# A change to a kernel

A Trainium2 kernel in raw Bass. Each change is traced through the code before it is run; then its result is given, and at the end why.

## The inputs

From the reference program:

~~~python
D_MODEL = 1024
BATCH = 1
SEQ = 256
DEPTH = 1
DEC_BATCH = 1
DEC_SEQ = 1024
PAST_LEN = 128
GRID_W = 64
NA_HEADS = 8
NA_HEAD_DIM = 64
NA_WIDTH = NA_HEADS * NA_HEAD_DIM
NA_KH_MAX = 8
NA_KW = 16
HG_HEADS = 4
HG_HEAD_DIM = 128
HG_WIDTH = HG_HEADS * HG_HEAD_DIM
HG_CHUNK = 64
N_EXPERTS = 16
EC_FACTOR = 2
D_FF = 2 * D_MODEL
IN_WIDTH = 3 * NA_WIDTH + 5 * HG_WIDTH + 2 * D_MODEL
ALPHA = (2 * DEPTH) ** 0.25
BETA = (8 * DEPTH) ** -0.25
LN_EPS = 1e-5
RMS_EPS = 1e-6
NEG_BIG = -1e30
F_MIN = 1e-30
kernel_name = 'hybrid_na_hgrn2_ec_encoder'
_drawn_inputs = setup_inputs
def setup_inputs(seed: int = 0) -> dict:
    key = jax.random.key(seed)
    ks = jax.random.split(key, 21)
    nrm = lambda k, shape, s: jax.random.normal(k, shape, jnp.float32) * s
    return {
        'x_prompt': nrm(ks[0], (BATCH, SEQ, D_MODEL), 1.0),
        'x_sample': nrm(ks[1], (DEC_BATCH, DEC_SEQ, D_MODEL), 1.0),
        'ln_in_g': 1.0 + nrm(ks[2], (D_MODEL,), 0.02),
        'ln_in_b': nrm(ks[3], (D_MODEL,), 0.02),
        'w_in': nrm(ks[4], (DEPTH, D_MODEL, IN_WIDTH), D_MODEL ** -0.5),
        'na_rpb': nrm(ks[5], (DEPTH, NA_HEADS, 2 * NA_KH_MAX - 1, 2 * NA_KW - 1), 0.1),
        'hg_lb_fwd': nrm(ks[6], (DEPTH, HG_WIDTH), 0.1),
        'hg_lb_bwd': nrm(ks[7], (DEPTH, HG_WIDTH), 0.1),
        'hg_norm_g': 1.0 + nrm(ks[8], (DEPTH, HG_WIDTH), 0.02),
        'w_branch_na': nrm(ks[9], (DEPTH, NA_WIDTH, D_MODEL), NA_WIDTH ** -0.5),
        'w_branch_hg': nrm(ks[10], (DEPTH, HG_WIDTH, D_MODEL), HG_WIDTH ** -0.5),
        'w_out': nrm(ks[11], (DEPTH, D_MODEL, D_MODEL), BETA * D_MODEL ** -0.5),
        'ln1_g': 1.0 + nrm(ks[12], (DEPTH, D_MODEL), 0.02),
        'ln1_b': nrm(ks[13], (DEPTH, D_MODEL), 0.02),
        'w_router': nrm(ks[14], (DEPTH, D_MODEL, N_EXPERTS), D_MODEL ** -0.5),
        'w_gate_e': nrm(ks[15], (DEPTH, N_EXPERTS, D_MODEL, D_FF), D_MODEL ** -0.5),
        'w_up_e': nrm(ks[16], (DEPTH, N_EXPERTS, D_MODEL, D_FF), D_MODEL ** -0.5),
        'w_down_e': nrm(ks[17], (DEPTH, N_EXPERTS, D_FF, D_MODEL), BETA * D_FF ** -0.5),
        'ln2_g': 1.0 + nrm(ks[18], (DEPTH, D_MODEL), 0.02),
        'ln2_b': nrm(ks[19], (DEPTH, D_MODEL), 0.02),
    }
def setup_inputs(seed=0):
    import zlib
    import numpy as np
    out = dict(_drawn_inputs(seed))
    spreads = {}
    factors = {'ln_in_b': 2.685,
     'na_rpb': 8.0,
     'hg_norm_g': 8.0,
     'ln1_g': 2.685,
     'ln2_g': 8.401,
     'ln2_b': 8.245,
     'ln1_b': 3.423}
    for name, (base, spread) in spreads.items():
        noise = np.random.default_rng([zlib.crc32(name.encode()), seed]).standard_normal(out[name].shape)
        drawn = base * np.exp(spread * noise) if base else spread * noise
        out[name] = __import__('jax').numpy.asarray(drawn.astype(out[name].dtype))
    for name, factor in factors.items():
        out[name] = (out[name] * factor).astype(out[name].dtype)
    return out
~~~

## The kernel

This version passes the check below. Parts that the changes do not touch are left out, as marked.

~~~python
import math
from contextlib import ExitStack
import concourse.bass as bass
from concourse import mybir
F32 = mybir.dt.float32
F32R = mybir.dt.float32r
I32 = mybir.dt.int32
U32 = mybir.dt.uint32
U8 = mybir.dt.uint8
ACT = mybir.ActivationFunctionType
ALU = mybir.AluOpType
AX = mybir.AxisListType
P = 128
D = 1024
KD = D // P
SEQS = ((0, 256), (256, 1024))
T = 1280
NT = T // P
GRID_W = 64
NA_HEADS, NA_DIM = 8, 64
KH, KW = 8, 16
HG_HEADS = 4
NAW = NA_HEADS * NA_DIM
HGW = HG_HEADS * P
IN_W = 3 * NAW + 5 * HGW + 2 * D
COL_Q, COL_K, COL_V = 0, NAW, 2 * NAW
COL_HQ, COL_ZF, COL_ZB, COL_I, COL_G = (3 * NAW + n * HGW for n in range(5))
COL_GATE = 3 * NAW + 5 * HGW
NE = 16
CAPS = (2 * 256 // NE, 2 * 1024 // NE)
TOK = CAPS[0] + CAPS[1]
FF = 2 * D
# ... lines 33 to 39 left out
class Steps:
    def __init__(self, per):
        self.per, self.base, self.n = per, 0, 0
    def round(self, r):
        assert self.n in (0, self.per), (self.n, self.per)
# ... lines 45 to 48 left out
class Stage:
# ... lines 50 to 53 left out
    def sb(self, name, shape, dt=F32):
        return self.ctx.enter_context(self.nc.sbuf_tensor(f"{self.name}_{name}", shape, dt))
    def ps(self, name, shape, dt=F32):
        return self.ctx.enter_context(self.nc.psum_tensor(f"{self.name}_{name}", shape, dt))
    def sem(self, name):
        self.semaphores.append(self.nc.alloc_semaphore(f"{self.name}_{name}"))
        return self.semaphores[-1]
    def sems(self, name, n):
        return [self.sem(f"{name}{i}") for i in range(n)]
    def release(self):
        if self.semaphores:
            self.nc.clear_and_free_semaphores(self.semaphores)
            self.nc.all_engine_barrier()
# ... lines 67 to 84 stand in the diff
    with ExitStack() as ctx:
        s = Stage(nc, ctx, "const")
        zeroed, made = s.sem("zeroed"), s.sem("made")
# ... lines 88 to 95 left out
def stage_norm_in(nc, ident, x, g, b, xln, xT_hi, xT_lo):
    with ExitStack() as ctx:
        s = Stage(nc, ctx, "ln0")
        x_in = s.sb("x_in", [P, 2, D])
        y = s.sb("y", [P, 2, D])
        g_all, b_all = s.sb("g_all", [P, D]), s.sb("b_all", [P, D])
        stats, mv = s.sb("stats", [P, 2, 6]), s.sb("mv", [P, 2])
        rstd, veps, minus_half = s.sb("rstd", [P, 1]), s.sb("veps", [P, 1]), s.sb("mhalf", [P, 1])
        tp = [s.ps(f"tp{u}", [P, D]) for u in range(2)]
        consts_in = s.sem("consts_in")
        x_ready, x_read = s.sems("x_ready", 2), s.sems("x_read", 2)
        half_made, var_eps = s.sem("half_made"), s.sem("var_eps")
        var_ready, rstd_ready = s.sem("var_ready"), s.sem("rstd_ready")
        chain, y_ready = s.sem("chain"), s.sems("y_ready", 2)
        y_stored, y_turned = s.sems("y_stored", 2), s.sems("y_turned", 2)
        hi_done, lo_done = s.sem("hi_done"), s.sems("lo_done", 2)
        with nc.Block() as block:
            @block.sync
            def _(sp):
                sp.dma_start(g_all[:], rows_of(g, D)).then_inc(consts_in, 16)
                sp.dma_start(b_all[:], rows_of(b, D)).then_inc(consts_in, 16)
                with sp.Fori(0, NT // 2) as i:
                    for u in range(2):
                        sp.wait_ge(x_read[u], i)
                        sp.dma_start(x_in[:, u, :], x[bass.ds((2 * i + u) * P, P), :]).then_inc(x_ready[u], 16)
            @block.vector
            def _(dve):
                dve.wait_ge(consts_in, 32)
                step = Steps(8)
                with dve.Fori(0, NT // 2) as i:
                    step.round(i)
                    for u in range(2):
# ... lines 128 to 140 left out
                        nc.vector.tensor_scalar(y[:, u, :], x_in[:, u, :], mv[:, 0:1], rstd[:], ALU.subtract,
                                                ALU.mult).then_inc(x_read[u], 1)
                        dve.wait_ge(x_read[u], i + 1)
                        nc.vector.tensor_tensor(y[:, u, :], y[:, u, :], g_all[:], ALU.mult).then_inc(chain, 1)
                        dve.wait_ge(chain, step.next())
                        nc.vector.tensor_tensor(y[:, u, :], y[:, u, :], b_all[:], ALU.add).then_inc(y_ready[u], 1)
# ... lines 147 to 157 left out
            def _(pool):
                nc.gpsimd.memset(minus_half[:], -0.5).then_inc(half_made, 1)
                pool.wait_ge(half_made, 1)
                with pool.Fori(0, NT // 2) as i:
                    for u in range(2):
                        t = 2 * i + u
                        count = held(pool, t + 1)
                        pool.wait_ge(half_made, 1)
                        pool.wait_ge(var_ready, count)
                        nc.gpsimd.tensor_scalar(veps[:], mv[:, 1:2], LN_EPS, None, ALU.add).then_inc(var_eps, 1)
# ... lines 168 to 170 left out
                        pool.wait_ge(half_made, 1)
                        pool.wait_ge(y_ready[u], count)
                        pool.dma_start(xln[bass.ds(t * P, P), :], y[:, u, :]).then_inc(y_stored[u], 16)
                for u in range(2):
                    pool.wait_ge(y_stored[u], 16 * (NT // 2))
# ... lines 176 to 196 left out
def stage_project(nc, w_in, h, xT_hi, xT_lo, bias_on_pool):
    NB = 5
    with ExitStack() as ctx:
# ... lines 200 to 206 left out
        copied, stored = s.sems("copied", NB), s.sems("stored", NB)
        w_view = w_in.rearrange("(k p) n -> p k n", p=P)
        with nc.Block() as block:
# ... lines 210 to 221 left out
            def _(act):
                def split(j, u, uses):
                    act.wait_ge(slab_done[u], uses)
                    for v in range(2):
                        act.wait_ge(w_ready[v], 16 * j + 16)
                        nc.scalar.activation(w_hi[:, u, 4 * v:4 * v + 4, :], raw[:, v], ACT.Copy)\
                          .then_inc(hi_done[v], 1)
# ... lines 229 to 250 left out
            def _(dve):
                def split(j, u):
                    for v in range(2):
                        dve.wait_ge(hi_done[v], j + 1)
                        nc.vector.tensor_tensor(w_lo[:, u, 4 * v:4 * v + 4, :], raw[:, v],
                                                w_hi[:, u, 4 * v:4 * v + 4, :].bitcast(F32), ALU.subtract)\
                          .then_inc(lo_done[v], 1)
# ... lines 258 to 296 left out
def attention_items():
    items = []
    for first, tokens in SEQS:
        rows = tokens // GRID_W
# ... lines 301 to 319 left out
def bias_tables(nc, padded, table, sems):
    loaded, masked = sems
    W = 2 * GRID_W - 1
    def on_pool(pool):
# ... lines 324 to 332 left out
        for half in range(2):
            rows = table[half * GRID_W:(half + 1) * GRID_W].rearrange("p h n c -> p (h n) c")
# ... lines 335 to 345 left out
def stage_attention(nc, ident, h, table, aT):
# ... lines 347 to 352 left out
    with ExitStack() as ctx:
# ... lines 354 to 364 left out
        loaded, stored, slot_done = s.sems("loaded", 2), s.sems("stored", 2), s.sems("slot_done", 2)
# ... lines 366 to 372 left out
        with nc.Block() as block:
# ... lines 374 to 393 left out
            def _(pe):
# ... lines 395 to 404 left out
                def turn(g, n):
# ... lines 406 to 446 left out
            def _(dve):
# ... lines 448 to 465 left out
                def norm(g, n):
# ... lines 467 to 530 left out
def stage_recurrence(nc, ident, h, lb_fwd, lb_bwd, o):
# ... lines 532 to 535 left out
    R = 2 + LEVELS
    NL = 1 + LEVELS
    with ExitStack() as ctx:
# ... lines 539 to 549 left out
        S = s.sb("S", [P, 2, NT, P])
# ... lines 551 to 597 left out
        with nc.Block() as block:
# ... lines 599 to 742 left out
            def _(dve):
                SETUP = 6 + 3 * LEVELS
                step = Steps(SETUP)
# ... lines 746 to 760 left out
                dve.wait_ge(chain, step.next())
                for n in range(LEVELS):
                    m = P >> (n + 1)
                    nc.vector.tensor_scalar(below[:], xor_i[:], 2.0 * m, None, ALU.is_lt).then_inc(chain, 1)
                    dve.wait_ge(chain, step.next())
                    nc.vector.scalar_tensor_tensor(mask[:, n, :], xor_i[:], float(m), below[:], ALU.is_ge, ALU.mult)\
                      .then_inc(chain, 1)
                    dve.wait_ge(chain, step.next())
# ... lines 769 to 777 left out
                with dve.Fori(0, HG_HEADS) as hd:
# ... lines 779 to 781 left out
                    for n, (a, count) in enumerate(CHUNK_GROUPS):
                        dve.wait_ge(sg_done, hd * NG + n + 1)
# ... lines 784 to 786 left out
                    for d in range(2):
                        dve.wait_ge(z_read, hd * 2 * NG + NG * (d + 1))
                        one_less, low = omlb[:, d, bass.ds(hd, 1)], lb[:, d, bass.ds(hd, 1)]
                        nc.vector.tensor_scalar(k[:, d], k[:, d], one_less, None, ALU.mult).then_inc(chain, 1)
                        count_of.next()
                        nc.vector.tensor_scalar(f[:, d], f[:, d], one_less, low, ALU.mult, ALU.add).then_inc(chain, 1)
# ... lines 793 to 804 left out
                    def differences(r):
                        if r >= 2:
                            wait_slot(dve, hd, r)
                            to, a, b = exponents(r)[3]
                            nc.vector.tensor_tensor(to, a, b, ALU.subtract).then_inc(dve_d, 1)
                    def weights(r):
# ... lines 811 to 813 left out
                        if r < 2:
                            nc.vector.tensor_tensor(y, y, k[:, r], ALU.mult).then_inc(w_ready, 1)
                            return
                        m = P >> (r - 1)
                        for side in range(2):
                            part = halves(chunked(y), m, side)
                            last = nc.vector.tensor_tensor(part, part, halves(chunked(k[:, side]), m, side), ALU.mult)
                        last.then_inc(w_ready, 1)
                    def gather(n):
                        for g, (a, count) in enumerate(CHUNK_GROUPS):
# ... lines 824 to 829 left out
                            else:
                                products = held(dve, (hd * NL + n) * NG + g + 1)
                                before = held(dve, (hd * NL + n - 1) * NG + g + 1)
# ... lines 833 to 837 left out
                    def states():
                        dve.wait_ge(dec_done, hd + 1)
                        steps = 0
                        for n, (d, a, count) in enumerate(ki_groups):
                            dve.wait_ge(ds_mm, hd * 2 * NG + n + 1)
                            order = list(range(a, a + count))
                            for c in order if d == 0 else reversed(order):
# ... lines 845 to 848 left out
                                add = sp_ps[n % 2][:, (c - a) * P:(c - a + 1) * P]
                                if c in (starts, ends)[d]:
                                    nc.vector.tensor_copy(S[:, d, to, :], add).then_inc(s_made, 1)
                                else:
                                    nc.vector.scalar_tensor_tensor(S[:, d, to, :], S[:, d, c, :], decay[:, d, c:c + 1],
                                                                   add, ALU.mult, ALU.add).then_inc(s_made, 1)
# ... lines 855 to 868 left out
def stage_mix(nc, ident, h, aT, o, norm_g, w_na, w_hg, mix):
    KB = NAW // P
    with ExitStack() as ctx:
        s = Stage(nc, ctx, "mix")
        wraw = s.sb("wraw", [P, KB, D])
        w_hi, w_lo = s.sb("w_hi", [P, 2, KB, D], F32R), s.sb("w_lo", [P, 2, KB, D], F32R)
        a_in, o_in, g_in = s.sb("a_in", [P, 2, KB, P]), s.sb("o_in", [P, 2, HGW]), s.sb("g_in", [P, 2, HGW])
# ... lines 876 to 895 stand in the diff
                for b, w in enumerate((w_na, w_hg)):
                    sp.wait_ge(w_lo_done, b)
                    sp.dma_start(wraw[:], w.rearrange("(k p) n -> p k n", p=P)).then_inc(w_in, 16)
                    if b == 0:
# ... lines 900 to 926 stand in the diff
                pool.wait_ge(norm_in, 16)
                pool.wait_ge(half_made, 1)
                def prepare(t, u, r):
                    pool.wait_ge(sg_done, t + 1)
                    nc.gpsimd.tensor_tensor(gg[:, u], g_in[:, u], sg[:, u], ALU.mult).then_inc(gg_half, 1)
                    pool.wait_ge(gg_half, t + 1)
                    nc.gpsimd.tensor_tensor(gg[:, u], gg[:, u], norm_all[:], ALU.mult).then_inc(gg_done, 1)
                    count = held(pool, t + 1)
                    pool.wait_ge(half_made, 1)
                    pool.wait_ge(ss_done, count)
                    nc.gpsimd.tensor_scalar(ss[:, u], ss[:, u], 1.0 / P, RMS_EPS, ALU.mult, ALU.add)\
                      .then_inc(var_done, 1)
                    pool.wait_ge(var_done, t + 1)
                    nc.gpsimd.tensor_tensor(rstd[:, u], ss[:, u], mhalf[:], ALU.pow).then_inc(rstd_done, 1)
                def add(t, u, r):
                    pool.wait_ge(stored[u], 16 * r)
                    for x in range(2):
                        if x == 0:
                            pool.wait_ge(prod_done, t + 1)
                        else:
# ... lines 947 to 958 stand in the diff
            def _(dve):
                for b in range(2):
                    dve.wait_ge(w_hi_done, b + 1)
# ... lines 962 to 995 stand in the diff
                def turn(t, u, r):
                    pe.wait_ge(oh_done, t + 1)
                    for k in range(KB):
                        last = nc.tensor.transpose(tp[u][:, k * P:(k + 1) * P], oh[:, u, k * P:(k + 1) * P], ident[:])
# ... lines 1000 to 1006 stand in the diff
                            pe.wait_ge(prod_done, t)
                        else:
                            pe.wait_ge(used[1 - u], r + u)
                        for b in range(2):
                            for k in range(KB):
                                hi, lo = act_hi[:, u, b, k, :], act_lo[:, u, b, k, :]
                                nc.tensor.matmul(acc[x][b][:], hi, w_hi[:, b, k, cols], start=(k == 0), stop=False)
# ... lines 1014 to 1021 stand in the diff
        wraw = s.sb("wraw", [P, 4, D])
        w_hi, w_lo = s.sb("w_hi", [P, KD, D], F32R), s.sb("w_lo", [P, KD, D], F32R)
        wr = s.sb("wr", [P, KD, NE])
        g_all, b_all = s.sb("g_all", [P, D]), s.sb("b_all", [P, D])
        mix_in, x_in = s.sb("mix_in", [P, 2, D]), s.sb("x_in", [P, 2, D])
        m_hi, m_lo = s.sb("m_hi", [P, 2, KD, P], F32R), s.sb("m_lo", [P, 2, KD, P], F32R)
        x1_sb, y_sb = s.sb("x1_sb", [P, 2, D]), s.sb("y_sb", [P, 2, D])
# ... lines 1029 to 1033 left out
        tp, tx = s.ps("tp", [P, D]), s.ps("tx", [P, D])
        acc = [s.ps(f"acc{x}", [P, 512]) for x in range(2)]
        lg, at = s.ps("lg", [P, NE]), s.ps("at", [NE, P])
        w_in, w_hi_done, w_lo_done, small_in = (s.sem(n) for n in ("w_in", "w_hi_done", "w_lo_done", "small_in"))
        x_read = s.sems("x_read", 2)
        loaded, stored_x, stored_y = s.sems("loaded", 2), s.sems("stored_x", 2), s.sems("stored_y", 2)
        (m_turned, m_hi_done, m_lo_done, acc_done, summed, chain, var_ready, var_eps, rstd_ready, centred, x1_done,
         y_done, x1_turned, x1_copied, lg_done, maxed, exp_done, inverted, aff_done, aff_turned, aff_copied,
         half_made) = (s.sem(n) for n in (
             "m_turned", "m_hi_done", "m_lo_done", "acc_done", "summed", "chain", "var_ready", "var_eps",
             "rstd_ready", "centred", "x1_done", "y_done", "x1_turned", "x1_copied", "lg_done", "maxed", "exp_done",
             "inverted", "aff_done", "aff_turned", "aff_copied", "half_made"))
        w_view = w_out.rearrange("(k p) n -> p k n", p=P)
        with nc.Block() as block:
            @block.sync
            def _(sp):
                for v in range(2):
                    sp.wait_ge(w_lo_done, v)
                    sp.dma_start(wraw[:], w_view[:, 4 * v:4 * v + 4, :]).then_inc(w_in, 16)
                    if v == 0:
                        sp.dma_start(wr[:], w_router.rearrange("(k p) e -> p k e", p=P)).then_inc(small_in, 16)
                        sp.dma_start(g_all[:], rows_of(g, D)).then_inc(small_in, 16)
                        sp.dma_start(b_all[:], rows_of(b, D)).then_inc(small_in, 16)
                def load(t, u, r):
                    sp.wait_ge(x_read[u], r)
# ... lines 1059 to 1065 stand in the diff
                    act.wait_ge(w_in, 16 * v + 16)
                    nc.scalar.activation(w_hi[:, 4 * v:4 * v + 4], wraw[:], ACT.Copy).then_inc(w_hi_done, 1)
                def split(t, u, r):
                    act.wait_ge(m_turned, t + 1)
                    for x in range(2):
                        last = nc.scalar.activation(m_hi[:, u, 4 * x:4 * x + 4],
                                                    tp[:, x * 512:(x + 1) * 512].rearrange("p (k c) -> p k c", k=4),
                                                    ACT.Copy)
                    last.then_inc(m_hi_done, 1)
                def scale(t, u, r):
                    act.wait_ge(x1_done, t + 1)
                    act.wait_ge(stored_y[u], 16 * r)
                    nc.scalar.activation(y_sb[:, u], x1_sb[:, u], ACT.Copy, scale=ALPHA).then_inc(y_done, 1)
                def route(t, u, r):
                    act.wait_ge(x1_turned, t + 1)
                    for x in range(2):
                        last = nc.scalar.activation(x1T[:, 4 * x:4 * x + 4],
                                                    tx[:, x * 512:(x + 1) * 512].rearrange("p (k c) -> p k c", k=4),
                                                    ACT.Copy)
# ... lines 1085 to 1091 stand in the diff
                pool.wait_ge(half_made, 1)
                def norm(t, u, r):
                    count = held(pool, t + 1)
                    pool.wait_ge(half_made, 1)
                    pool.wait_ge(var_ready, count)
                    nc.gpsimd.tensor_scalar(veps[:], mv[:, 1:2], LN_EPS, None, ALU.add).then_inc(var_eps, 1)
                    pool.wait_ge(var_eps, t + 1)
                    nc.gpsimd.tensor_tensor(rstd[:], veps[:], mhalf[:], ALU.pow).then_inc(rstd_ready, 1)
                    rows = bass.ds(t * P, P)
                    pool.wait_ge(x1_done, t + 1)
                    pool.dma_start(x1[rows, :], x1_sb[:, u]).then_inc(stored_x[u], 16)
                    count = held(pool, t + 1)
# ... lines 1104 to 1110 stand in the diff
            @block.vector
            def _(dve):
                for v in range(2):
                    dve.wait_ge(w_hi_done, v + 1)
                    nc.vector.tensor_tensor(w_lo[:, 4 * v:4 * v + 4], wraw[:],
                                            w_hi[:, 4 * v:4 * v + 4].bitcast(F32), ALU.subtract)\
                      .then_inc(w_lo_done, 1)
                dve.wait_ge(small_in, 48)
                def split(t, u, r):
                    dve.wait_ge(m_hi_done, t + 1)
                    for x in range(2):
                        last = nc.vector.tensor_tensor(m_lo[:, u, 4 * x:4 * x + 4],
                                                       tp[:, x * 512:(x + 1) * 512].rearrange("p (k c) -> p k c", k=4),
                                                       m_hi[:, u, 4 * x:4 * x + 4].bitcast(F32), ALU.subtract)
                    last.then_inc(m_lo_done, 1)
                def norm(t, u, r):
                    for x in range(2):
                        cols = slice(x * 512, (x + 1) * 512)
                        dve.wait_ge(acc_done, 2 * t + x + 1)
                        nc.vector.scalar_tensor_tensor(x_in[:, u, cols], x_in[:, u, cols], ALPHA, acc[x][:],
                                                       ALU.mult, ALU.add).then_inc(summed, 1)
# ... lines 1132 to 1134 left out
                    count = held(dve, 3 * t + 2)
# ... lines 1136 to 1142 left out
                    nc.vector.tensor_scalar(x1_sb[:, u], x_in[:, u], mv[:, 0:1], rstd[:], ALU.subtract, ALU.mult)\
                      .then_inc(x_read[u], 1)
                    dve.wait_ge(x_read[u], r + 1)
                    nc.vector.tensor_tensor(x1_sb[:, u], x1_sb[:, u], g_all[:], ALU.mult).then_inc(chain, 1)
                    dve.wait_ge(chain, 3 * t + 3)
                    nc.vector.tensor_tensor(x1_sb[:, u], x1_sb[:, u], b_all[:], ALU.add).then_inc(x1_done, 1)
                def route(t, u, r):
                    dve.wait_ge(lg_done, t + 1)
                    nc.vector.tensor_reduce(nmax[:], lg[:], AX.X, ALU.max, negate=True).then_inc(maxed, 1)
                    dve.wait_ge(exp_done, t + 1)
                    nc.vector.reciprocal(inv[:], total[:]).then_inc(inverted, 1)
                    dve.wait_ge(inverted, t + 1)
# ... lines 1155 to 1161 stand in the diff
                def turn(t, u, r):
                    pe.wait_ge(loaded[u], 32 * r + 32)
                    pe.wait_ge(m_lo_done, t)
# ... lines 1165 to 1167 left out
                def product(t, u, r):
                    pe.wait_ge(m_lo_done, t + 1)
                    for x in range(2):
# ... lines 1171 to 1177 left out
                        last.then_inc(acc_done, 1)
                def route(t, u, r):
# ... lines 1180 to 1186 left out
                    for k in range(KD):
                        last = nc.tensor.matmul(lg[:], x1T[:, k, :], wr[:, k, :], start=(k == 0), stop=(k == KD - 1))
                    last.then_inc(lg_done, 1)
# ... lines 1190 to 1196 stand in the diff
        best, at, at_f = s.sb("best", [NE, TOK]), s.sb("at", [NE, TOK], U32), s.sb("at_f", [NE, TOK])
        tp = s.ps("tp", [P, 2, 2, NE])
        cleared, chain, found, turned, made = (s.sem(n) for n in ("cleared", "chain", "found", "turned", "made"))
        first_slot = (0, CAPS[0])
        with nc.Block() as block:
# ... lines 1202 to 1206 left out
            def _(dve):
                steps = 0
                for n, (start, count) in enumerate(SEQS):
# ... lines 1210 to 1225 left out
                for n, (start, _) in enumerate(SEQS):
                    cols = slice(first_slot[n], first_slot[n] + CAPS[n])
                    nc.vector.tensor_scalar(at_f[:, cols], at[:, cols], float(start), None, ALU.add).then_inc(found, 1)
                dve.wait_ge(turned, 1)
                dve.wait_ge(cleared, 2)
                for n in range(2):
                    nc.vector.tensor_copy(gates[n][:], tp[0:CAPS[n], n, 0, :]).then_inc(made, 1)
# ... lines 1233 to 1242 left out
def stage_experts(nc, ident, x1, w_gate, w_up, w_down, gates, picks, y):
# ... lines 1244 to 1246 left out
    CP, CS = CAPS
    with ExitStack() as ctx:
# ... lines 1249 to 1261 left out
        w_ready = s.sems("w_ready", RING)
        gate_mm, up_mm, down_mm = s.sems("gate_mm", 2), s.sems("up_mm", 2), s.sems("down_mm", SLICES)
        silu_done, hdn_made, down_copied = s.sems("silu_done", 2), s.sems("hdn_made", 2), s.sems("down_copied", 2)
        gathered, in_turned, in_read = s.sem("gathered"), s.sem("in_turned"), s.sem("in_read")
        out_turned, out_read, added = s.sem("out_turned"), s.sem("out_read"), s.sem("added")
        at_ready = s.sem("at_ready")
# ... lines 1268 to 1273 left out
        with nc.Block() as block:
# ... lines 1275 to 1289 left out
            def _(pool):
                def gather(e):
                    for n in range(2):
                        nc.gpsimd.tensor_copy(at_in[n][:], picks[n][:, bass.ds(e, 1)]).then_inc(at_ready, 1)
# ... lines 1294 to 1300 left out
                with pool.Fori(0, NE) as e:
                    pool.wait_ge(in_turned, 3 * e + 3)
                    pool.wait_ge(added, 32 * e)
                    for n in range(2):
                        nc.gpsimd.tensor_copy(at_out[n][:], picks[n][:, bass.ds(e, 1)]).then_inc(at_ready, 1)
# ... lines 1306 to 1311 left out
                    for n, src in enumerate((out_p, out_s)):
                        pool.indirect_dma_start(y, bass.IndirectOffsetOnAxis(at_out[n][:], 0), src[:], None,
                                                compute_op=ALU.add).then_inc(added, 16)
# ... lines 1315 to 1317 left out
            def _(pe):
# ... lines 1319 to 1333 left out
                def turn_out(e):
                    for j in range(4):
# ... lines 1336 to 1339 left out
                        part, b = (slice(0, CS), slice(CS, TOK))[j % 2], 1 - j % 2
# ... lines 1341 to 1394 left out
            def _(dve):
# ... lines 1396 to 1404 left out
                with dve.Fori(0, NE) as e:
                    for n in range(UNITS):
# ... lines 1407 to 1411 left out
                        nc.vector.tensor_tensor(hdn[:, 2 * n:2 * n + 2, :], sil[:, b], up_ps[b][:], ALU.mult)\
# ... lines 1413 to 1415 left out
                    for j in range(4):
# ... lines 1417 to 1419 left out
                        nc.vector.tensor_scalar(to[:, half], turn_ps[x][0:CAPS[x], :], gates[x][:, bass.ds(e, 1)], None,
                                                ALU.mult).then_inc(out_read, 1)
def stage_norm_out(nc, y, g, b, out):
    with ExitStack() as ctx:
        s = Stage(nc, ctx, "ln2")
        x_in, x_out = s.sb("x_in", [P, 2, D]), s.sb("x_out", [P, 2, D])
        g_all, b_all = s.sb("g_all", [P, D]), s.sb("b_all", [P, D])
        stats, mv, veps, rstd, mhalf = (s.sb(n, sh) for n, sh in (
            ("stats", [P, 2, 2, 6]), ("mv", [P, 2, 2]), ("veps", [P, 2]), ("rstd", [P, 2]), ("mhalf", [P, 1])))
        consts_in, half_made, var_eps, chain, var_ready = (s.sem(n) for n in (
            "consts_in", "half_made", "var_eps", "chain", "var_ready"))
        rstd_ready, x_ready, x_read, out_ready, stored = (s.sems(n, 2) for n in (
            "rstd_ready", "x_ready", "x_read", "out_ready", "stored"))
        with nc.Block() as block:
            @block.sync
            def _(sp):
                sp.dma_start(g_all[:], rows_of(g, D)).then_inc(consts_in, 16)
                sp.dma_start(b_all[:], rows_of(b, D)).then_inc(consts_in, 16)
# ... lines 1438 to 1444 stand in the diff
                    dve.wait_ge(x_ready[u], 16 * r + 16)
                    for x in range(2):
                        nc.vector.bn_stats(stats[:, u, x, :], x_in[:, u, x * 512:(x + 1) * 512]).then_inc(chain, 1)
                    count = held(dve, 2 * t + 2)
# ... lines 1449 to 1451 left out
                def shift(t, u, r):
                    dve.wait_ge(out_ready[u], 2 * r + 1)
                    nc.vector.tensor_tensor(x_out[:, u], x_out[:, u], b_all[:], ALU.add).then_inc(out_ready[u], 1)
                def centre(t, u, r):
                    dve.wait_ge(stored[u], 16 * r)
                    dve.wait_ge(var_ready, t + 1)
                    dve.wait_ge(rstd_ready[u], r + 1)
# ... lines 1459 to 1465 stand in the diff
                pool.wait_ge(half_made, 1)
                pool.wait_ge(consts_in, 32)
                def invert(t, u, r):
                    count = held(pool, t + 1)
                    pool.wait_ge(half_made, 1)
                    pool.wait_ge(var_ready, count)
                    nc.gpsimd.tensor_scalar(veps[:, u:u + 1], mv[:, u, 1:2], LN_EPS, None, ALU.add).then_inc(var_eps, 1)
                    pool.wait_ge(var_eps, t + 1)
                    nc.gpsimd.tensor_tensor(rstd[:, u:u + 1], veps[:, u:u + 1], mhalf[:], ALU.pow)\
                      .then_inc(rstd_ready[u], 1)
# ... lines 1476 to 1488 stand in the diff
          w_gate, w_up, w_down, ln2_g, ln2_b, out):
    def scratch(name, shape):
        return nc.dram_tensor(name, shape, F32).ap()
    xln, h, aT, o = scratch("xln", [T, D]), scratch("h", [T, IN_W]), scratch("aT", [NAW, T]), scratch("o", [T, HGW])
    mix, x1, y = scratch("mix", [T, D]), scratch("x1", [T, D]), scratch("y", [T, D])
    padded = nc.dram_tensor("padded", [NA_HEADS * (2 * KH - 1), GRID_W, 2 * GRID_W - 1], F32)
    with ExitStack() as ctx:
# ... lines 1496 to 1498 left out
        with ExitStack() as bias:
            b = Stage(nc, bias, "bias")
            table = b.sb("table", [P, NA_HEADS, NROW, GRID_W])
            with ExitStack() as front:
# ... lines 1503 to 1506 left out
                on_pool = [bias_pad(nc, rpb, padded.ap(), wide, f.sems("pad", 3)),
                           bias_tables(nc, padded, table, f.sems("table", 2))]
# ... lines 1509 to 1512 left out
        gates = [s.sb(f"gates{n}", [CAPS[n], NE]) for n in range(2)]
        picks = [s.sb(f"picks{n}", [CAPS[n], NE + 1], U32) for n in range(2)]
        with ExitStack() as routing:
            affT = Stage(nc, routing, "route").sb("affT", [NE, T])
            stage_out(nc, ident, mix, xln, w_out, ln1_g, ln1_b, w_router, x1, y, affT)
            stage_choose(nc, ident, affT, gates, picks)
        stage_experts(nc, ident, x1, w_gate, w_up, w_down, gates, picks, y)
# ... lines 1520 to 1542 left out
~~~

## The check

Each version is built for the chip and then run in the instruction-level simulator with its race detector on. The run must end, and the outputs must be finite and agree with the reference within bounds. A version can fail by a data race, a semaphore race, a deadlock, NaN or inf, wrong values, a read of memory that it has not written, or a refusal by the build. The simulator fills memory that was never written with NaN and refuses most reads of bytes that still belong to an earlier tile.

## Change 1, to the kernel above

~~~diff
--- before.py
+++ after.py
@@ -67,18 +67,19 @@
 def held(eng, count):
     return count if isinstance(count, int) else eng.to_reg(count)
 def in_steps(eng, parts):
-    def step(i, u, whole):
-        for n, part in enumerate(parts):
-            if whole or 0 <= 2 * i + u - n < NT:
-                part(2 * i + u - n, (u - n) % 2, i + (u - n) // 2)
-    assert len(parts) <= 3 and NT % 2 == 0
-    for u in range(2):
-        step(0, u, False)
-    with eng.Fori(1, NT // 2) as i:
+    last = max(lag for lag, _ in parts)
+    def step(i, u):
+        for lag, part in parts:
+            if not isinstance(i, int) or 0 <= 2 * i + u - lag < NT:
+                part(2 * i + u - lag, (u - lag) % 2, i + (u - lag) // 2)
+    first = (last + 1) // 2
+    for n in range(2 * first):
+        step(n // 2, n % 2)
+    with eng.Fori(first, NT // 2) as i:
         for u in range(2):
-            step(i, u, True)
-    for u in range(2):
-        step(NT // 2, u, False)
+            step(i, u)
+    for n in range(NT, NT + last):
+        step(n // 2, n % 2)
 def rows_of(vector_ap, n):
     return bass.AP(vector_ap.tensor, offset=vector_ap.offset, ap=[[0, P], [1, n]])
 def stage_consts(nc, ident):
@@ -876,20 +877,21 @@
         gates = s.sb("gates", [P, 2, 2, D])
         norm_all = s.sb("norm_all", [P, HGW])
         act_hi, act_lo = (s.sb(n, [P, 2, 2, KB, P], F32R) for n in ("act_hi", "act_lo"))
-        sg, gg, sq, oh = (s.sb(n, [P, 2, HGW]) for n in ("sg", "gg", "sq", "oh"))
+        sg, gg, sq, on, oh = (s.sb(n, [P, 2, HGW]) for n in ("sg", "gg", "sq", "on", "oh"))
         ss, rstd, mhalf = s.sb("ss", [P, 2, HG_HEADS]), s.sb("rstd", [P, 2, HG_HEADS]), s.sb("mhalf", [P, HG_HEADS])
         prod = s.sb("prod", [P, 2, 2, 2, 512])
         out = s.sb("out", [P, 2, D])
         tp = [s.ps(f"tp{u}", [P, 512]) for u in range(2)]
         acc = [[s.ps(f"acc{x}{b}", [P, 512]) for b in range(2)] for x in range(2)]
         w_in, w_hi_done, w_lo_done, norm_in = (s.sem(n) for n in ("w_in", "w_hi_done", "w_lo_done", "norm_in"))
-        loaded, stored = s.sems("loaded", 2), s.sems("stored", 2)
-        used, gates_done = s.sems("used", 2), s.sem("gates_done")
-        (sg_done, a_hi, a_lo, gg_half, gg_done, half_made, chain, ss_done, var_done, rstd_done, oh_done,
-         oh_turned, o_hi, o_lo, acc_done, prod_done) = (s.sem(n) for n in (
-             "sg_done", "a_hi", "a_lo", "gg_half", "gg_done", "half_made", "chain", "ss_done",
-             "var_done", "rstd_done", "oh_done", "oh_turned", "o_hi", "o_lo", "acc_done", "prod_done"))
-        out_done = s.sem("out_done")
+        loaded, gates_in, stored = s.sems("loaded", 2), s.sems("gates_in", 2), s.sems("stored", 2)
+        multiplied = s.sems("multiplied", 2)
+        formed, used, gates_done = s.sems("formed", 2), s.sems("used", 2), s.sem("gates_done")
+        (sg_done, a_hi, a_lo, gg_half, gg_done, half_made, squared, scaled, ss_done, var_done, rstd_done, oh_done,
+         oh_turned, o_hi, acc_done, prod_done) = (s.sem(n) for n in (
+             "sg_done", "a_hi", "a_lo", "gg_half", "gg_done", "half_made", "squared", "scaled", "ss_done",
+             "var_done", "rstd_done", "oh_done", "oh_turned", "o_hi", "acc_done", "prod_done"))
+        out_done = s.sems("out_done", 2)
         with nc.Block() as block:
             @block.sync
             def _(sp):
@@ -900,27 +902,34 @@
                         sp.dma_start(norm_all[:], rows_of(norm_g, HGW)).then_inc(norm_in, 16)
                 def load(t, u, r):
                     rows = bass.ds(t * P, P)
-                    sp.wait_ge(used[u], r)
+                    sp.wait_ge(formed[u], r)
                     sp.dma_start(a_in[:, u], aT[:, rows].rearrange("(k p) t -> p k t", p=P)).then_inc(loaded[u], 16)
                     sp.dma_start(o_in[:, u], o[rows, :]).then_inc(loaded[u], 16)
                     sp.dma_start(g_in[:, u], h[rows, COL_G:COL_G + HGW]).then_inc(loaded[u], 16)
-                    sp.dma_start(gates[:, u].rearrange("p b n -> p (b n)"), h[rows, COL_GATE:COL_GATE + 2 * D])\
-                      .then_inc(loaded[u], 16)
-                in_steps(sp, [load])
+                def load_gates(t, u, r):
+                    sp.wait_ge(used[u], r)
+                    sp.dma_start(gates[:, u].rearrange("p b n -> p (b n)"),
+                                 h[bass.ds(t * P, P), COL_GATE:COL_GATE + 2 * D]).then_inc(gates_in[u], 16)
+                in_steps(sp, [(0, load), (1, load_gates)])
             @block.scalar
             def _(act):
                 for b in range(2):
                     act.wait_ge(w_in, 16 * b + 16)
                     nc.scalar.activation(w_hi[:, b], wraw[:], ACT.Copy).then_inc(w_hi_done, 1)
                 def prepare(t, u, r):
-                    act.wait_ge(loaded[u], 64 * r + 64)
+                    act.wait_ge(loaded[u], 48 * r + 48)
+                    act.wait_ge(formed[u], r)
                     nc.scalar.activation(sg[:, u], g_in[:, u], ACT.Sigmoid).then_inc(sg_done, 1)
+                def form(t, u, r):
+                    act.wait_ge(multiplied[u], r)
                     nc.scalar.activation(act_hi[:, u, 0], a_in[:, u], ACT.Copy).then_inc(a_hi, 1)
-                    nc.scalar.activation(gates[:, u], gates[:, u], ACT.Sigmoid).then_inc(gates_done, 1)
                     act.wait_ge(oh_turned, t + 1)
                     nc.scalar.activation(act_hi[:, u, 1], tp[u][:].rearrange("p (k c) -> p k c", k=KB), ACT.Copy)\
                       .then_inc(o_hi, 1)
-                in_steps(act, [prepare])
+                def open_gates(t, u, r):
+                    act.wait_ge(gates_in[u], 16 * r + 16)
+                    nc.scalar.activation(gates[:, u], gates[:, u], ACT.Sigmoid).then_inc(gates_done, 1)
+                in_steps(act, [(0, prepare), (1, form), (2, open_gates)])
             @block.gpsimd
             def _(pool):
                 nc.gpsimd.memset(mhalf[:], -0.5).then_inc(half_made, 1)
@@ -947,12 +956,12 @@
                             pool.wait_ge(used[u], r + 1)
                         last = nc.gpsimd.tensor_tensor(out[:, u, x * 512:(x + 1) * 512], prod[:, u, x, 0],
                                                        prod[:, u, x, 1], ALU.add)
-                    last.then_inc(out_done, 1)
-                    count = held(pool, t + 1)
+                    last.then_inc(out_done[u], 1)
+                    count = held(pool, r + 1)
                     pool.wait_ge(half_made, 1)
-                    pool.wait_ge(out_done, count)
+                    pool.wait_ge(out_done[u], count)
                     pool.dma_start(mix[bass.ds(t * P, P), :], out[:, u]).then_inc(stored[u], 16)
-                in_steps(pool, [prepare, add])
+                in_steps(pool, [(0, prepare), (3, add)])
                 for u in range(2):
                     pool.wait_ge(stored[u], 16 * (NT // 2))
             @block.vector
@@ -962,34 +971,41 @@
                     nc.vector.tensor_tensor(w_lo[:, b], wraw[:], w_hi[:, b].bitcast(F32), ALU.subtract)\
                       .then_inc(w_lo_done, 1)
                 def prepare(t, u, r):
-                    dve.wait_ge(loaded[u], 64 * r + 64)
-                    nc.vector.tensor_tensor(sq[:, u], o_in[:, u], o_in[:, u], ALU.mult).then_inc(chain, 1)
-                    dve.wait_ge(chain, 2 * t + 1)
+                    dve.wait_ge(loaded[u], 48 * r + 48)
+                    nc.vector.tensor_tensor(sq[:, u], o_in[:, u], o_in[:, u], ALU.mult).then_inc(squared, 1)
+                    dve.wait_ge(squared, t + 1)
                     nc.vector.tensor_reduce(ss[:, u], sq[:, u].rearrange("p (h c) -> p h c", c=P), AX.X, ALU.add)\
                       .then_inc(ss_done, 1)
+                def form(t, u, r):
                     dve.wait_ge(a_hi, t + 1)
                     nc.vector.tensor_tensor(act_lo[:, u, 0], a_in[:, u], act_hi[:, u, 0].bitcast(F32), ALU.subtract)\
                       .then_inc(a_lo, 1)
                     dve.wait_ge(rstd_done, t + 1)
-                    nc.vector.tensor_tensor(sq[:, u].rearrange("p (h c) -> p h c", c=P),
+                    nc.vector.tensor_tensor(on[:, u].rearrange("p (h c) -> p h c", c=P),
                                             o_in[:, u].rearrange("p (h c) -> p h c", c=P),
                                             rstd[:, u].unsqueeze(2).to_broadcast([P, HG_HEADS, P]), ALU.mult)\
-                      .then_inc(chain, 1)
-                    dve.wait_ge(chain, 2 * t + 2)
+                      .then_inc(scaled, 1)
+                    dve.wait_ge(scaled, t + 1)
                     dve.wait_ge(gg_done, t + 1)
-                    nc.vector.tensor_tensor(oh[:, u], sq[:, u], gg[:, u], ALU.mult).then_inc(oh_done, 1)
+                    nc.vector.tensor_tensor(oh[:, u], on[:, u], gg[:, u], ALU.mult).then_inc(oh_done, 1)
+                def split(t, u, r):
                     dve.wait_ge(o_hi, t + 1)
                     nc.vector.tensor_tensor(act_lo[:, u, 1], tp[u][:].rearrange("p (k c) -> p k c", k=KB),
-                                            act_hi[:, u, 1].bitcast(F32), ALU.subtract).then_inc(o_lo, 1)
+                                            act_hi[:, u, 1].bitcast(F32), ALU.subtract)\
+                      .then_inc(formed[u], 1)
                 def weigh(t, u, r):
                     dve.wait_ge(gates_done, t + 1)
+                    dve.wait_ge(out_done[u], r)
                     for x in range(2):
-                        dve.wait_ge(acc_done, 2 * t + x + 1)
+                        if x == 0:
+                            dve.wait_ge(acc_done, t + 1)
+                        else:
+                            dve.wait_ge(multiplied[u], r + 1)
                         for b in range(2):
                             last = nc.vector.tensor_tensor(prod[:, u, x, b], acc[x][b][:],
                                                            gates[:, u, b, x * 512:(x + 1) * 512], ALU.mult)
                         last.then_inc(prod_done if x == 0 else used[u], 1)
-                in_steps(dve, [prepare, weigh])
+                in_steps(dve, [(0, prepare), (1, form), (3, weigh), (1, split)])
             @block.tensor
             def _(pe):
                 pe.wait_ge(w_lo_done, 2)
@@ -1000,7 +1016,7 @@
                     last.then_inc(oh_turned, 1)
                 def product(t, u, r):
                     pe.wait_ge(a_lo, t + 1)
-                    pe.wait_ge(o_lo, t + 1)
+                    pe.wait_ge(formed[u], r + 1)
                     for x in range(2):
                         cols = slice(x * 512, (x + 1) * 512)
                         if x == 0:
@@ -1014,8 +1030,8 @@
                                 nc.tensor.matmul(acc[x][b][:], hi, w_lo[:, b, k, cols], start=False, stop=False)
                                 last = nc.tensor.matmul(acc[x][b][:], lo, w_hi[:, b, k, cols], start=False,
                                                         stop=(k == KB - 1))
-                        last.then_inc(acc_done, 1)
-                in_steps(pe, [turn, product])
+                        last.then_inc(acc_done if x == 0 else multiplied[u], 1)
+                in_steps(pe, [(1, turn), (2, product)])
 def stage_out(nc, ident, mix, xln, w_out, g, b, w_router, x1, y, affT):
     with ExitStack() as ctx:
         s = Stage(nc, ctx, "out")
@@ -1059,7 +1075,7 @@
                     rows = bass.ds(t * P, P)
                     sp.dma_start(mix_in[:, u], mix[rows, :]).then_inc(loaded[u], 16)
                     sp.dma_start(x_in[:, u], xln[rows, :]).then_inc(loaded[u], 16)
-                in_steps(sp, [load])
+                in_steps(sp, [(0, load)])
             @block.scalar
             def _(act):
                 for v in range(2):
@@ -1085,7 +1101,7 @@
                     last.then_inc(x1_copied, 1)
                     act.wait_ge(maxed, t + 1)
                     nc.scalar.activation(aff[:], lg[:], ACT.Exp, bias=nmax[:], accum_out=total[:]).then_inc(exp_done, 1)
-                in_steps(act, [split, scale, route])
+                in_steps(act, [(0, split), (1, scale), (2, route)])
             @block.gpsimd
             def _(pool):
                 nc.gpsimd.memset(mhalf[:], -0.5).then_inc(half_made, 1)
@@ -1104,7 +1120,7 @@
                     pool.wait_ge(half_made, 1)
                     pool.wait_ge(y_done, count)
                     pool.dma_start(y[rows, :], y_sb[:, u]).then_inc(stored_y[u], 16)
-                in_steps(pool, [norm])
+                in_steps(pool, [(0, norm)])
                 for u in range(2):
                     pool.wait_ge(stored_x[u], 16 * (NT // 2))
                     pool.wait_ge(stored_y[u], 16 * (NT // 2))
@@ -1155,7 +1171,7 @@
                     nc.vector.tensor_scalar(aff[:], aff[:], inv[:], None, ALU.mult).then_inc(aff_done, 1)
                     dve.wait_ge(aff_turned, t + 1)
                     nc.vector.tensor_copy(affT[:, bass.ds(t * P, P)], at[:]).then_inc(aff_copied, 1)
-                in_steps(dve, [split, norm, route])
+                in_steps(dve, [(0, split), (1, norm), (2, route)])
             @block.tensor
             def _(pe):
                 pe.wait_ge(w_lo_done, 2)
@@ -1190,7 +1206,7 @@
                     pe.wait_ge(aff_done, t + 1)
                     pe.wait_ge(aff_copied, t)
                     nc.tensor.transpose(at[:], aff[:], ident[:]).then_inc(aff_turned, 1)
-                in_steps(pe, [turn, product, route])
+                in_steps(pe, [(0, turn), (1, product), (2, route)])
 def stage_choose(nc, ident, affT, gates, picks):
     with ExitStack() as ctx:
         s = Stage(nc, ctx, "choose")
@@ -1438,7 +1454,7 @@
                 def load(t, u, r):
                     sp.wait_ge(x_read[u], r)
                     sp.dma_start(x_in[:, u], y[bass.ds(t * P, P), :]).then_inc(x_ready[u], 16)
-                in_steps(sp, [load])
+                in_steps(sp, [(0, load)])
             @block.vector
             def _(dve):
                 def measure(t, u, r):
@@ -1459,7 +1475,7 @@
                     nc.vector.tensor_scalar(x_out[:, u], x_in[:, u], mv[:, u, 0:1], rstd[:, u:u + 1], ALU.subtract,
                                             ALU.mult).then_inc(x_read[u], 1)
                 dve.wait_ge(consts_in, 32)
-                in_steps(dve, [measure, centre, shift])
+                in_steps(dve, [(0, measure), (1, centre), (2, shift)])
             @block.gpsimd
             def _(pool):
                 nc.gpsimd.memset(mhalf[:], -0.5).then_inc(half_made, 1)
@@ -1476,13 +1492,13 @@
                 def scale(t, u, r):
                     pool.wait_ge(x_read[u], r + 1)
                     nc.gpsimd.tensor_tensor(x_out[:, u], x_out[:, u], g_all[:], ALU.mult).then_inc(out_ready[u], 1)
-                in_steps(pool, [invert, scale])
+                in_steps(pool, [(0, invert), (1, scale)])
             @block.scalar
             def _(act):
                 def store(t, u, r):
                     act.wait_ge(out_ready[u], 2 * r + 2)
                     act.dma_start(out[bass.ds(t * P, P), :], x_out[:, u]).then_inc(stored[u], 16)
-                in_steps(act, [store])
+                in_steps(act, [(0, store)])
                 for u in range(2):
                     act.wait_ge(stored[u], 16 * (NT // 2))
 def build(nc, x, ln_in_g, ln_in_b, w_in, rpb, lb_fwd, lb_bwd, norm_g, w_na, w_hg, w_out, ln1_g, ln1_b, w_router,
~~~

### Trace

1. The hunks, in order.
- `in_steps` now takes `(lag, part)` pairs, with a prologue of `2 * first` steps, a `Fori(first, 5)` and an epilogue of `last` steps.
- Mix declarations: new buffer `on`; new semaphores `gates_in`, `multiplied`, `formed`, `squared`, `scaled`, and `out_done` per slot; `chain`, `o_lo` go.
- Mix SP: `load` waits on `formed`; `gates` loads move to `load_gates`, lag 1.
- Mix ACT: split into `prepare` 0, `form` 1, `open_gates` 2.
- Mix Pool: `add` moves to lag 3 with `out_done[u]`.
- Mix DVE: `prepare` 0, `form` 1, `weigh` 3, `split` 1, in that order.
- Mix PE: `turn` lag 1, `product` lag 2; the second half counts on `multiplied[u]`.
- Stages out and ln2: the same parts with explicit lags.

2. `in_steps` by hand. DVE has last=3, first=2. The prologue runs n=0..3: at n=3 `weigh` gets t=0, slot (1-3)%2=0, r=1-1=0. Loop i=2,u=0: t=1, slot 1, r=2+(-3//2)=0. Loop i=4,u=1: `prepare` t=9, `weigh` t=6, slot 0, r=3. The epilogue n=10..12 gives `weigh` t=7,8,9; at n=12, slot 1 and r=6-2=4. `form` and `split` run t=9 at n=10, and `prepare` is filtered out. Each part therefore runs t=0..9 once. ACT and PE have last=2, first=1: at i=1,u=0, lag 2 gives t=0. Lag-0-only lists give first=0, an empty prologue and `Fori(0, 5)`, whose register waits on 0 are met at once. Lags 0,1,2 in out and ln2 cover what the old enumerate covered. Indexing closes.

3. Declarations. The 16 unpacked names match the 16 strings in order, `squared, scaled` replacing `chain` and `o_lo` dropped from both sides. `on` adds 2*512*4 = 4 KiB. The printed mix buffers come to about 170 KiB against roughly 208 usable; what enclosing scopes hold is left out, and the growth is small. PSUM stays at six one-bank tensors. The new operands are SBUF tensors on DVE and ACT; no Pool operand is in PSUM.

4. Can the reload of `a_in`, `o_in`, `g_in` for t+2 overtake a reader? SP waits `formed[u] >= r`, which `split` raises. `split(t)` waits `o_hi`, behind `oh_turned`, behind `oh_done(t)`. Before `oh`, DVE waited `gg_done`, which follows Pool's read of `g_in`, which follows ACT's `sg`. ACT's `a_in` read is `a_hi`, awaited by DVE. DVE's `a_in` read for `act_lo` stands earlier in its strict FIFO queue, and `scaled` is waited on after it. `o_in` is read by `sq` and `on`, both earlier. Every reader is behind `formed`. `loaded[u]` takes three DMAs, 48 per round; the next round starts only after both waiters have passed, so a partial count cannot satisfy a wait.

5. Are the intermediate buffers rewritten too soon?
- `sg[u]`: ACT's `wait_ge(formed[u], r)` puts it behind tile t-2's `gg_done`.
- `gg[u]`: Pool waits `sg_done`, which follows that same `formed`, so DVE's `oh(t-2)` read is over.
- `sq[u]`: the reduce of t ends before `rstd_done(t)`, awaited in `form(t)`, a step before `prepare(t+2)`.
- `ss[u]`, `rstd[u]`: DVE reduces t+2 after `form(t)` awaited `rstd_done` and `scaled`.
- `on[u]`, `oh[u]`: `form(t+2)` comes after `split(t)` awaited `o_hi(t)`, so DVE's `on` read and PE's `oh` read are finished.
- `on` is written in `form` before its read, with `scaled >= t+1` between.

6. `act_hi` and `act_lo`. ACT's `form(t)` waits `multiplied[u] >= r`, product t-2 complete: for t=2, r=1, `multiplied[0]>=1` is product 0. That product awaited `a_lo` and `formed`, so DVE's reads of `act_hi` are over too. DVE writes `act_lo` only after `a_hi` or `o_hi`, both behind the same wait. This closes on `multiplied`.

7. PSUM. `tp[u]` is written by `turn(t)` after `oh_done >= t+1`. DVE reached that `oh` after `split(t-2)`, which awaited ACT's `o_hi`; the `gg_done(t)` chain also runs through `formed[u]`. ACT and DVE do not read `tp[u]` together, since `split` awaits `o_hi`. `acc[0]`: PE waits `prod_done >= t`. `acc[1]`: `used[1 - u] >= r + u`; t=4 needs `used[1]>=2`, raised by tiles 1 and 3; t=5 needs `used[0]>=3`, by 0, 2 and 4. DVE reads `acc[0]` after `acc_done >= t+1`, now one increment per tile, and `acc[1]` after `multiplied[u] >= r+1`. The Trainium skill states that matmuls complete in program order, so the last one's increment covers the group. No collision.

8. `gates` and `prod`. `load_gates(t)` waits `used[u] >= r`, raised by the second half of `weigh(t-2)`, after all four reads of that slot. ACT's in-place sigmoid awaits `gates_in[u] >= 16r+16`; `weigh` awaits `gates_done`. Does `weigh(t)` overwrite `prod[u]` while Pool adds t-2? `dve.wait_ge(out_done[u], r)` orders it: t=3 waits `out_done[1]>=1`, tile 1. `out[u]` is still guarded by `stored[u] >= 16r`, and the store waits `out_done[u] >= r+1`.

9. Can the longer lags close a cycle? Step n of each engine needs:
- SP: `formed(n-2)`, then `used(n-3)`.
- ACT: `loaded(n)`, `formed(n-2)`, `multiplied(n-3)`, `oh_turned(n-1)`, `gates_in(n-2)`.
- Pool: `sg_done(n)`, `ss_done(n)`, then `prod_done(n-3)`, `used(n-3)`.
- PE: `oh_done(n-1)`, then `formed(n-2)`, `used(n-3)`.
- DVE: `loaded(n)`, `a_hi(n-1)`, `rstd_done(n-1)`, `gates_done(n-3)`, product n-3, `out_done(n-5)`, `o_hi(n-1)`.

DVE step n `prepare` needs SP's step-n load, behind SP step n-1's `used(n-4)`, raised in DVE step n-1. `form(n-1)` needs ACT step n's `a_hi`, behind product n-3 in PE step n-1, whose `used(n-4)` is again from DVE step n-1. `weigh(n-3)` needs that product, and `gates_done(n-3)` from ACT step n-1. `split(n-1)` needs ACT's `o_hi`, PE step n's `turn`, and `oh_done(n-1)` from `form` two parts earlier; that turn stands before product n-2 on PE. Pool's step-n add needs DVE step n, while DVE step n needs Pool only up to step n-1. All dependencies point backward, also at n=0..3 and n=10..12, where parts are only skipped.

10. Semaphore ambiguity: each new compute semaphore has one producing engine, so a threshold names one increment. `gates_in[u]` has one DMA in flight, since the next awaits `used[u]`, behind `gates_done`. Final increments have waiters inside the block.

11. Weighing: no fault was found. The riskiest access is the early reload of `a_in`, `o_in`, `g_in`, closed by `sp.wait_ge(formed[u], r)` with the chain of step 4. Arithmetic and operand values are unchanged. The forecast is a pass, the remaining doubt being the left-out allocations and register use.

Verdict before the run: it passes the check (chance of passing: 88 in 100).

### Result

The version passed the check.

## Why change 1 passed

A near version failed with a data race:

~~~text
RaceCondition: Single-core race (core 0)
WRITE(mix_prod) without proper synchronization with prior op READ(mix_prod) which is Pool instruction #224, but this WRITE is only synchronized with Pool instructions through #223.
Prior Instruction I-4652 :  PL TensorTensor wait:S[mix_prod_done]>=R[Pool_tmp_4649] out=[dt.float32@mix_out_set:[[2048, 128], [1, 512]]] in=[dt.float32@mix_prod_set:[[4096, 128], [1, 512]], dt.float32@mix_prod_set+512:[[4096, 128], [1, 512]]] op=AluOpType.add 
[cut]
~~~

From that version to this one:

~~~diff
--- before.py
+++ after.py
@@ -892,5 +892,5 @@
              "sg_done", "a_hi", "a_lo", "gg_half", "gg_done", "half_made", "squared", "scaled", "ss_done",
              "var_done", "rstd_done", "oh_done", "oh_turned", "o_hi", "acc_done", "prod_done"))
-        out_done = s.sem("out_done")
+        out_done = s.sems("out_done", 2)
         with nc.Block() as block:
             @block.sync
@@ -957,8 +957,8 @@
                         last = nc.gpsimd.tensor_tensor(out[:, u, x * 512:(x + 1) * 512], prod[:, u, x, 0],
                                                        prod[:, u, x, 1], ALU.add)
-                    last.then_inc(out_done, 1)
-                    count = held(pool, t + 1)
+                    last.then_inc(out_done[u], 1)
+                    count = held(pool, r + 1)
                     pool.wait_ge(half_made, 1)
-                    pool.wait_ge(out_done, count)
+                    pool.wait_ge(out_done[u], count)
                     pool.dma_start(mix[bass.ds(t * P, P), :], out[:, u]).then_inc(stored[u], 16)
                 in_steps(pool, [(0, prepare), (3, add)])
@@ -996,4 +996,5 @@
                 def weigh(t, u, r):
                     dve.wait_ge(gates_done, t + 1)
+                    dve.wait_ge(out_done[u], r)
                     for x in range(2):
                         if x == 0:
~~~

The easiest place to break was the reuse of `prod`. DVE `weigh(t)` overwrites slot u while Pool `add(t-2)` may still read it; `dve.wait_ge(out_done[u], r)` orders the two. The count is exact: for t=8, r=4, met by tiles 0, 2, 4, 6.

The near version had a single `out_done` and no such wait in DVE. While `form` runs, `rstd_done` orders the reuse by accident. DVE step n awaits `rstd_done(n-1)`, which Pool raises after `add(n-5)`, the earlier reader of the slot that `weigh(n-3)` takes.

At n=11 `form` is skipped. The latest Pool instruction that DVE waits for is the one that raises `rstd_done(9)`, and `add(6)` stands behind `prepare(9)` on Pool, so `weigh(8)` is unordered with it.

The message fits: a Pool add on `mix_prod_set` at offset 0 (slot 0, first half), with a register count, so inside the `Fori`, and likely tile 6; #223 is likely the `pow` of `prepare(9)`. The write is not named. Before the change, `add` at lag 1 stood ahead of the next `prepare`, and `rstd_done` covered it.

The rule, from the message and the code: an engine's write must be synchronized with another engine's earlier reads of the same bytes.

On a chip. No chip run of this version is shown, and a pass in the simulator leaves that open.

The trace in hindsight. The forecast was right. Step 8 decided it: it asked whether `weigh(t)` overwrites `prod[u]` while Pool adds t-2, and closed that with `dve.wait_ge(out_done[u], r)`. Its example, t=3 waiting for `out_done[1]>=1`, recounts correctly, though there `rstd_done` would also have ordered the reuse; only the epilogue tiles 8 and 9 depend on the new wait. Step 11 named the early reload of `a_in`, `o_in`, `g_in` as riskiest, while the near version broke on `prod`; that reload is closed as step 4 states. Step 3 and step 11 left allocation and register use open because of unprinted lines; the pass settles both for the build.

To carry over. When a software-pipeline lag between a producer and a consumer grows, recheck each double-buffered slot's reuse in the epilogue too, where skipped parts take their incidental waits with them.
